# A change to a kernel

A Trainium2 kernel in raw Bass. Each change is traced through the code before it is run; then its result is given, and at the end why.

## The inputs

From the reference program:

~~~python
D_MODEL = 1024
BATCH = 1
SEQ = 256
DEPTH = 1
HEAD_DIM = 64
SCALE = HEAD_DIM ** -0.5
NSA_HEADS = 8
NSA_GROUPS = 2
NSA_HPG = NSA_HEADS // NSA_GROUPS
CMP_LEN = 32
CMP_STRIDE = 16
CMP_HIDDEN = 128
SEL_BLOCK = 64
SEL_TOPN = 8
WINDOW = 256
WIN_QBLOCK = 128
MOBA_HEADS = 4
MOBA_BLOCK = 256
MOBA_TOPK = 3
MEM_LEN = 256
MEM_HEADS = 4
GATHER_QCHUNK = 32
N_BRANCHES = 3
D_FF = -(-8 * D_MODEL // (3 * 256)) * 256
REL_BUCKETS = 32
REL_MAX_DIST = 128
N_BIAS_HEADS = NSA_HEADS + MOBA_HEADS
RMS_EPS = 1e-6
NEG_INF = -1e30
FORCE_SCORE = 1e4
NSA_Q_W = NSA_HEADS * HEAD_DIM
NSA_KV_W = NSA_GROUPS * HEAD_DIM
NSA_GATE_W = NSA_HEADS * 3
MOBA_W = MOBA_HEADS * HEAD_DIM
MEM_W = MEM_HEADS * HEAD_DIM
SPLIT_SIZES = (NSA_Q_W,) + (NSA_KV_W,) * 6 + (NSA_GATE_W,) + (MOBA_W,) * 3 + (MEM_W,) + (D_MODEL,) * N_BRANCHES
IN_WIDTH = sum(SPLIT_SIZES)
kernel_name = 'hybrid_nsa_moba_memory_block'
_drawn_inputs = setup_inputs
def setup_inputs(seed: int = 0) -> dict:
    key = jax.random.key(seed)
    ks = jax.random.split(key, 24)
    def nrm(k, shape, scale):
        return jax.random.normal(k, shape, jnp.float32) * scale
    def gain(k):
        return 1.0 + 0.05 * jax.random.normal(k, (DEPTH, D_MODEL), jnp.float32)
    return {
        'x': nrm(ks[0], (BATCH, SEQ, D_MODEL), 1.0),
        'mem': nrm(ks[1], (BATCH, MEM_LEN, D_MODEL), 1.0),
        'rel_bias': nrm(ks[2], (REL_BUCKETS, N_BIAS_HEADS), 0.1),
        'pre_mix_g': gain(ks[3]),
        'mem_norm_g': gain(ks[4]),
        'post_mix_g': gain(ks[5]),
        'w_in': nrm(ks[6], (DEPTH, D_MODEL, IN_WIDTH), D_MODEL ** -0.5),
        'cmp_pos_k': nrm(ks[7], (DEPTH, CMP_LEN, HEAD_DIM), 0.02),
        'cmp_w1_k': nrm(ks[8], (DEPTH, CMP_LEN * HEAD_DIM, CMP_HIDDEN), (CMP_LEN * HEAD_DIM) ** -0.5),
        'cmp_w2_k': nrm(ks[9], (DEPTH, CMP_HIDDEN, HEAD_DIM), CMP_HIDDEN ** -0.5),
        'cmp_pos_v': nrm(ks[10], (DEPTH, CMP_LEN, HEAD_DIM), 0.02),
        'cmp_w1_v': nrm(ks[11], (DEPTH, CMP_LEN * HEAD_DIM, CMP_HIDDEN), (CMP_LEN * HEAD_DIM) ** -0.5),
        'cmp_w2_v': nrm(ks[12], (DEPTH, CMP_HIDDEN, HEAD_DIM), CMP_HIDDEN ** -0.5),
        'w_mem_kv': nrm(ks[13], (DEPTH, D_MODEL, 2 * MEM_W), D_MODEL ** -0.5),
        'w_nsa_o': nrm(ks[14], (DEPTH, NSA_Q_W, D_MODEL), NSA_Q_W ** -0.5),
        'w_moba_o': nrm(ks[15], (DEPTH, MOBA_W, D_MODEL), MOBA_W ** -0.5),
        'w_mem_o': nrm(ks[16], (DEPTH, MEM_W, D_MODEL), MEM_W ** -0.5),
        'w_mix_out': nrm(ks[17], (DEPTH, D_MODEL, D_MODEL), D_MODEL ** -0.5),
        'pre_ffn_g': gain(ks[18]),
        'post_ffn_g': gain(ks[19]),
        'w_ffn_gate': nrm(ks[20], (DEPTH, D_MODEL, D_FF), D_MODEL ** -0.5),
        'w_ffn_up': nrm(ks[21], (DEPTH, D_MODEL, D_FF), D_MODEL ** -0.5),
        'w_ffn_down': nrm(ks[22], (DEPTH, D_FF, D_MODEL), D_FF ** -0.5),
    }
def setup_inputs(seed=0):
    import zlib
    import numpy as np
    out = dict(_drawn_inputs(seed))
    spreads = {}
    factors = {'mem_norm_g': 2.885, 'cmp_pos_k': 64.0, 'cmp_pos_v': 14.984, 'rel_bias': 3.505}
    for name, (base, spread) in spreads.items():
        noise = np.random.default_rng([zlib.crc32(name.encode()), seed]).standard_normal(out[name].shape)
        drawn = base * np.exp(spread * noise) if base else spread * noise
        out[name] = __import__('jax').numpy.asarray(drawn.astype(out[name].dtype))
    for name, factor in factors.items():
        out[name] = (out[name] * factor).astype(out[name].dtype)
    return out
~~~

## The kernel

This version passes the check below. Parts that the changes do not touch are left out, as marked.

~~~python
from contextlib import ExitStack
import concourse.bass as bass
from concourse import mybir
F32 = mybir.dt.float32
F32R = mybir.dt.float32r
ALU = mybir.AluOpType
ACT = mybir.ActivationFunctionType
AX = mybir.AxisListType.X
P = 128
SEQ = 256
TILES = SEQ // P
D = 1024
KD = D // P
HD = 64
SCALE = HD ** -0.5
NSA_H, GROUPS, HPG = 8, 2, 4
# ... lines 17 to 23 left out
KF = D_FF // P
# ... lines 25 to 29 left out
SLICE = 512
ATT_TAIL = ATT_W - 4 * SLICE
RAW, SUBS = 4, 4
AHEAD = SUBS - 1
B_ATT, B_MEMKV, B_TAIL, B_GATE, B_MOBA, B_MEM, B_GATE_NSA, B_NSA, B_MIX, B_GU, B_DOWN = 0, 4, 5, 6, 10, 12, 14, 16, 18, 20, 31
GU_BLOCKS, GU_W = 11, 256
U_GU, U_DOWN = 32, 54
UNITS = U_DOWN + 2 * KF // 4
V_GATE, V_MOBA, V_MEM, V_GATE_NSA, V_NSA, V_MIX, V_GU, V_DOWN = 24, 40, 42, 44, 52, 56, 2 * U_GU, 2 * U_DOWN
# ... lines 39 to 41 left out
QK_BATCHES = [("compress", 0), ("q", Q_NSA), ("q", Q_NSA + 2), ("k", K_SEL), ("q", Q_MOBA), ("k", K_MOBA), ("k", K_MEM), ("q", Q_MEM)]
QK_COMPRESS, QK_LAST = 0, 7
G_W, MASK_W = 384, 127
G_ROOM = 64
# ... lines 46 to 56 left out
                jobs.append((kind, h, Q_NSA + i, keys, h))
    return jobs
def ends_group(job):
    return job % 4 == 3
# ... lines 61 to 66 stand in the diff
    jobs = job_plan()
    xf = a["x"][0].rearrange("(t p) d -> p t d", p=P)
    memf = a["mem"][0].rearrange("(t p) d -> p t d", p=P)
    gxt, memt = a["gx"], a["memt"].rearrange("(k p) n -> p k n", p=P)
# ... lines 71 to 76 left out
    with ExitStack() as ctx:
        def sb(name, shape, dt=F32, stack=ctx):
            return stack.enter_context(nc.sbuf_tensor(name, shape, dt))
        def psum(name, shape):
            return ctx.enter_context(nc.psum_tensor(name, shape, F32))
        def sem(name):
            return ctx.enter_context(nc.semaphore(name))
# ... lines 84 to 95 stand in the diff
        eps = sb("eps", [P, 1])
        ssq = sb("ssq", [P, 8, TILES])
        part = sb("part", [P, 2, 2, TILES])
        rstd = sb("rstd", [P, 8, TILES])
        small = sb("small", [P, 48])
        with ExitStack() as s:
            memh = sb("memh", [P, KD, SEQ], F32R, s)
            with ExitStack() as early:
                memt0 = sb("memt0", [P, KD, SEQ], F32, early)
            meml = sb("meml", [P, KD, SEQ], F32R, s)
# ... lines 106 to 111 left out
        late = ExitStack()
# ... lines 113 to 147 left out
            jst = sb("jst", [P, 5, JOBS, TILES], F32, s)
        with late:
            ah = sb("ah", [P, KF, SEQ], F32R, late)
# ... lines 151 to 158 stand in the diff
        sbank = psum("sbank", [P, 2, 512])
        ptb = psum("ptb", [P, 512])
        ob = psum("ob", [P, 512])
        quad = [sbank[:, 0], sbank[:, 1], ptb[:], ob[:]]
        loaded = [sem(f"loaded{i}") for i in range(RAW)]
        hi_done = sem("hi_done")
        lo_done = sem("lo_done")
        mm_done = sem("mm_done")
        acc0_done = sem("acc0_done")
        ev = [sem("ev0"), sem("ev1")]
        xd, xsd, memd, memtd = sem("xd"), sem("xsd"), sem("memd"), sem("memtd")
        xtd = [sem(f"xtd{i}") for i in range(5)]
        constd = sem("constd")
        sub0d, sub2d = [sem(f"sub0d{i}") for i in range(2)], sem("sub2d")
        posd, biasd, cmpd, gpostd = sem("posd"), sem("biasd"), sem("cmpd"), sem("gpostd")
        grow_done, g_stored, tb_d = sem("grow_done"), sem("g_stored"), sem("tb_d")
        out_d = sem("out_d")
        zeroed = sem("zeroed")
        dve_c = sem("dve_c")
        ssq_done, root_done, rstd_done = sem("ssq_done"), sem("root_done"), sem("rstd_done")
        tp_done, th_done, tl_done = sem("tp_done"), sem("th_done"), sem("tl_done")
        eps_set, bias_row = sem("eps_set"), sem("bias_row")
        xh_done, xl_done, memh_done, meml_done = sem("xh_done"), sem("xl_done"), sem("memh_done"), sem("meml_done")
        tbc_done = sem("tbc_done")
        qk_pe, qk_ev = sem("qk_pe"), [sem("qk_ev0"), sem("qk_ev1")]
        cmp_pos, cmp_g, cmp_pe, cmp_dve, cmp_act = sem("cmp_pos"), sem("cmp_g"), sem("cmp_pe"), sem("cmp_dve"), sem("cmp_act")
        s_done, x_done, e_done, r_done, p_done = (sem("s_done"), sem("x_done"), sem("e_done"), sem("r_done"),
                                                  sem("p_done"))
        t_done, te_done, pv_done = sem("t_done"), sem("te_done"), sem("pv_done")
        oh_done, ol_done = sem("oh_done"), sem("ol_done")
# ... lines 189 to 197 stand in the diff
            return c - SLICE if c >= SLICE else 3 * SLICE + c
        def prob_cols(kind, t):
            if kind == "mem":
                return 256 * t, 256 * t + 256
            return (0, 128) if t == 0 else (128, 384)
        def turned_pairs(beta):
            kind, first = QK_BATCHES[beta]
            return (qt if kind == "q" else kt)[:, first:first + 2, :]
        def qk_bank(beta):
            bank = ob[:] if beta == QK_LAST else sbank[:, beta % 2]
            return bank.rearrange("p (a n) -> p a n", a=2)
        def compress_bank(kv):
            return (sbank[:, 0], ptb[:])[kv][:, 0:SEQ]
# ... lines 211 to 213 left out
        def half_rows(side):
            return slice(HD * side, HD * side + HD)
        def pair_queries(dst, src):
            return (dst.rearrange("p (i g d) -> p g i d", g=GROUPS, i=HPG),
# ... lines 218 to 242 stand in the diff
                else:
                    load.then_inc(loaded[1], 32)
            plain(2, w_in, 0, SLICE)
            plain(3, w_in, 4, SLICE)
            sp.dma_start(x0[:], xf).then_inc(xd, 16)
            def projection(b):
                w, c, width = (w_memkv, 0, SLICE) if b == B_MEMKV else \
                    (w_in, SLICE * min(b, B_MEMKV), ATT_TAIL if b == B_TAIL else SLICE)
                for half in range(2):
                    plain(2 * b + half, w, 4 * half, c, width)
            projection(2)
            sp.wait_ge(grow_done, 2)
            sp.dma_start(g_scratch, grow[:]).then_inc(g_stored, 16)
            sp.dma_start(memt0[:], memt).then_inc(memtd, 16)
            projection(3)
            sp.dma_start(mems[:], memf).then_inc(memd, 16)
            projection(B_MEMKV)
            sp.wait_ge(g_stored, 16)
            sp.dma_start(tb[:], bass.AP(g_scratch.tensor, 0, [[1, P], [G_W, BIAS_H], [1, SEQ]])).then_inc(tb_d, 16)
            projection(B_TAIL)
            u = 2 * B_GATE
            for gate_blocks, weights in (((2, 3, 4, 5), (w_moba, w_mem)), ((0, 1), ())):
# ... lines 265 to 268 left out
                for w in weights:
                    unit(u, u % RAW, [(raw[:, u % RAW, 2 * n:2 * n + 2, :], w[:, :, SLICE * n:SLICE * n + SLICE])
# ... lines 271 to 275 left out
            for n in range(2):
                for half in range(2):
                    plain(u, w_mix, 4 * half, SLICE * n)
                    u += 1
            def gate_up(i, j):
                for half in range(2):
                    u, slot = U_GU + 2 * i + half, (2 * j + half) % RAW
# ... lines 283 to 292 stand in the diff
                for c in (0, 2):
                    n, k = divmod(4 * j + c, KF)
                    cut.append((raw[:, u % RAW, c:c + 2, :], w_down[:, k:k + 2, SLICE * n:SLICE * n + SLICE]))
                unit(u, u % RAW, cut)
            for t in range(TILES):
                for n in range(2):
                    c = slice(SLICE * n, SLICE * n + SLICE)
                    sp.wait_ge(fin_done[n], t + 1)
                    sp.dma_start(outf[:, t, c], xs[:, t, c]).then_inc(out_d, 16)
            sp.wait_ge(out_d, 16 * 4)
        @block.gpsimd
        def _(pool):
# ... lines 305 to 313 left out
            pool.wait_ge(mm_done, 4)
# ... lines 315 to 323 left out
            for t, seen in ((0, 7), (1, NCMP)):
                src = tb[:, 0:NSA_H, 96 + P * t:97 + P * t]
# ... lines 326 to 330 left out
            for n, (kind, *_r) in enumerate(jobs):
                pool.wait_ge(r_done, n + 1)
                for t in range(TILES):
                    lo, hi = prob_cols(kind, t)
                    ins = nc.gpsimd.tensor_scalar(sx[:, n % 2, lo:hi], sx[:, n % 2, lo:hi], jst[:, 4, n, t:t + 1], 1.0,
                                                  ALU.mult, ALU.mult)
# ... lines 337 to 339 left out
            nc.gpsimd.dma_start(gpost[:], bass.AP(a["post_mix_g"].tensor, 0, [[0, P], [1, D]])).then_inc(gpostd, 16)
            for t in range(TILES):
                pool.wait_ge(ev[t], B_MIX + 2)
# ... lines 343 to 359 stand in the diff
                elif k in (4, 5):
                    act.wait_ge(sub2d, 16)
                else:
                    act.wait_ge(loaded[k // 4], 32)
                nc.scalar.activation(wh[:, k // 2, k % 2], raw[:, k // 4, k % 4], ACT.Copy).then_inc(hi_done, 1)
# ... lines 365 to 372 stand in the diff
                    act.wait_ge(acc0_done, b + 1)
                else:
                    act.wait_ge(mm_done, v_last + 1)
            def round_hi(r, j):
                act.wait_ge(tp_done, 4 * (r - 2) + j + 1)
                bank = quad[j]
                if r == 3:
                    t, k0 = j // 2, 4 * (j % 2)
                    for kk in range(4):
                        g = 2 * KD + k0 + kk
                        ins = nc.scalar.activation(xh[:, k0 + kk, P * t:P * t + P], bank[:, P * kk:P * kk + P], ACT.Copy,
                                                   scale=gcol[:, g:g + 1])
# ... lines 385 to 390 left out
            def x_hi(k):
                act.wait_ge(xtd[k if k < 2 else 1 + k // 2], 16)
                nc.scalar.activation(xh[:, k], xt0[:, k], ACT.Copy, scale=gcol[:, KD + k:KD + k + 1]).then_inc(xh_done, 1)
            def mem_hi(k):
                nc.scalar.activation(memh[:, k], memt0[:, k], ACT.Copy, scale=gcol[:, k:k + 1]).then_inc(memh_done, 1)
            def roots(i, t0=0, t1=TILES):
                nc.scalar.activation(small[:, 2 * i + t0:2 * i + t1], ssq[:, i, t0:t1], ACT.Sqrt, bias=eps[:],
                                     scale=1.0 / D).then_inc(root_done, 1)
# ... lines 399 to 402 left out
            def squares_of(i, src, t):
                nc.scalar.activation(src[:, t], src[:, t], ACT.Square, accum_out=ssq[:, i, t:t + 1]).then_inc(ssq_done, 1)
# ... lines 405 to 410 left out
            def evac_cols(b):
                v_last = 4 * b + 3
                hi_to(v_last + AHEAD)
                act.wait_ge(rstd_done, 2 if b >= B_MEMKV else 1)
                wait_block(b, 0, v_last)
                if b == B_MEMKV:
                    dst, i, w = kvm[:, 0, :], 0, SLICE
                else:
                    w, c = width(v_last), pat_col(SLICE * min(b, B_MEMKV))
                    dst, i = pat[:, 0, c:c + w], 1
                src = acc[:, b % 2, 0, 0:w]
                if b == B_ATT:
                    dst, src = pair_queries(dst, src)
# ... lines 424 to 428 left out
            def compress_input(kv):
                bank = compress_bank(kv)
                for g in range(GROUPS):
                    for jj in range(2):
                        src = bank[HD * g:HD * g + HD, jj:jj + 1]
# ... lines 434 to 466 left out
            nc.scalar.activation(gsig[:], pat[:, :, pat_col(C_GN):pat_col(C_GN) + 3 * NSA_H], ACT.Tanh,
                    scale=0.5).then_inc(cmp_act, 1)
# ... lines 469 to 476 left out
            def evac_gate(b, v_last):
                for t in range(TILES):
# ... lines 479 to 481 left out
                    nc.scalar.activation(gates[:, t, c:c + SLICE], acc[:, b % 2, t], ACT.Tanh,
                                         scale=rstd[:, 4, t:t + 1]).then_inc(ev[t], 1)
            def evac_pt(n):
# ... lines 485 to 487 left out
                nc.scalar.activation(turned[n % 6], ptb[:].rearrange("p (t q) -> p t q", t=2), ACT.Copy).then_inc(te_done, 1)
            def evac_o(n):
                if ends_group(n):
                    p, count = group_output(n)
                    act.wait_ge(pv_done, n // 4 + 1)
                    nc.scalar.activation(oh[:, p:p + count, :], ob[:, 0:256 * count].rearrange("p (a n) -> p a n", a=count),
                                         ACT.Copy).then_inc(oh_done, 1)
            for n in range(JOBS + 2):
                hi_to(V_GATE + n + AHEAD)
                if n == CMP_SLOT:
                    act.wait_ge(t_done, CMP_SLOT)
                    nc.scalar.activation(pct[:], ptb[:], ACT.Copy).then_inc(te_done, 1)
                if n < JOBS:
                    kind = jobs[n][0]
                    act.wait_ge(x_done, n + 1)
                    src = sbank if kind == "mem" else sx
                    if n >= 2:
                        act.wait_ge(t_done, t_count(n - 2))
                    for t in range(TILES):
                        lo, hic = prob_cols(kind, t)
# ... lines 508 to 521 left out
            hi_to(V_NSA - 1 + AHEAD)
            evac_gate(B_GATE_NSA + 1, V_NSA - 1)
            hi_to(V_NSA + 2 + AHEAD)
            for j in range(2):
                round_hi(2, j)
            hi_to(V_MIX + AHEAD)
            for j in range(2, 4):
                round_hi(2, j)
            nc.scalar.preload_act_table(ACT.Sqrt)
            def squares(i, n, t, b, v_last):
# ... lines 532 to 538 stand in the diff
                squares(0, 0, t, B_MIX, V_MIX + 3)
            hi_to(V_MIX + 7)
            squares(0, 1, 0, B_MIX + 1, V_MIX + 7)
            act.wait_ge(sum_done, 1)
            roots(2, 0, 1)
            hi_to(V_GU + 1)
            round_hi(3, 0)
            hi_to(V_GU + 2)
# ... lines 547 to 550 left out
            hi_to(V_GU + 3)
            for j in (2, 3):
                round_hi(3, j)
            hi_to(V_GU + AHEAD + 3)
            for n in range(2):
                act.wait_ge(x1_done[n], 2)
            for t in range(TILES):
                nc.scalar.activation(yb[:, t], xs[:, t], ACT.Square, accum_out=ssq[:, 3, t:t + 1]).then_inc(ssq_done, 1)
            act.wait_ge(ssq_done, 6)
# ... lines 560 to 594 stand in the diff
                hi_to(v_last + AHEAD)
                for t in range(TILES):
                    squares(1, n, t, B_DOWN + n, v_last)
                    if n:
                        act.wait_ge(sum_done, 3 + t)
                        roots(4, t, t + 1)
# ... lines 601 to 611 stand in the diff
                                        ALU.subtract).then_inc(lo_done, 1)
# ... lines 613 to 619 stand in the diff
                chain[0] += 1
                ins.then_inc(dve_c, 1)
                dve.wait_ge(dve_c, chain[0])
            def wait_block(b, t, v_last):
                if t == 0:
                    dve.wait_ge(acc0_done, b + 1)
                else:
                    dve.wait_ge(mm_done, v_last + 1)
            def round_lo(r, j):
                dve.wait_ge(th_done, 4 * (r - 2) + j + 1)
                bank = quad[j]
                if r == 3:
                    t, k0 = j // 2, 4 * (j % 2)
                    for kk in range(4):
# ... lines 634 to 644 left out
            def x_lo(k):
                dve.wait_ge(xh_done, k + 1)
                nc.vector.scalar_tensor_tensor(xl[:, k], xt0[:, k], gcol[:, KD + k:KD + k + 1], xh[:, k].bitcast(F32),
                                               ALU.mult, ALU.subtract).then_inc(xl_done, 1)
            def mem_lo(k):
                dve.wait_ge(memh_done, k + 1)
                nc.vector.scalar_tensor_tensor(meml[:, k], memt0[:, k], gcol[:, k:k + 1], memh[:, k].bitcast(F32),
                                               ALU.mult, ALU.subtract).then_inc(meml_done, 1)
            nc.vector.memset(eps[:], EPS).then_inc(eps_set, 1)
            def reciprocals(i, slot):
                nc.vector.reciprocal(rstd[:, slot, :], small[:, 2 * i:2 * i + 2]).then_inc(rstd_done, 1)
# ... lines 656 to 660 left out
            nc.vector.tensor_scalar(grow[:, MASK_W:MASK_W + SEQ], ob[0:BIAS_H, 0:SEQ], 1.0 / SCALE, None,
                                    ALU.mult).then_inc(grow_done, 1)
            nc.vector.memset(grow[:, 0:MASK_W], MASKED / SCALE)
            nc.vector.memset(grow[:, MASK_W + SEQ:G_W], 0.0).then_inc(grow_done, 1)
# ... lines 665 to 674 left out
            def evac_cols(b):
# ... lines 676 to 678 left out
                if b == B_MEMKV:
                    dst, i, w = kvm[:, 1, :], 0, SLICE
                else:
                    w, c = width(v_last), pat_col(SLICE * min(b, B_MEMKV))
                    dst, i = pat[:, 1, c:c + w], 1
                src = acc[:, b % 2, 1, 0:w]
                if b == B_ATT:
                    dst, src = pair_queries(dst, src)
                nc.vector.tensor_scalar(dst, src, rstd[:, i, 1:2], None, ALU.mult).then_inc(ev[1], 1)
            def compress_input_v():
                bank = compress_bank(1)
                dve.wait_ge(qk_pe, QK_COMPRESS + 1)
                for g in range(GROUPS):
                    for jj in range(2):
                        src = bank[HD * g:HD * g + HD, jj:jj + 1]
# ... lines 694 to 783 left out
            for n in range(JOBS + 2):
                if n < JOBS:
# ... lines 786 to 789 left out
                    else:
                        if n >= 2:
                            dve.wait_ge(t_done, t_count(n - 2))
                        for t in range(TILES):
                            c0, c1 = prob_cols(kind, t)
                            nc.vector.tensor_tensor(sx[:, n % 2, c0:c1], sbank[:, n % 2, c0:c1], tb[:, bh, c1 - c0 - 1::-1],
                                    ALU.add).then_inc(dve_c, 1)
# ... lines 797 to 804 left out
                    nc.vector.tensor_scalar(jst[:, 1, n, :], jst[:, 0, n, :], -SCALE, None, ALU.mult).then_inc(x_done, 1)
# ... lines 806 to 810 left out
                if n < JOBS:
                    dve.wait_ge(e_done, n + 1)
                    if kind in ("sel", "win"):
                        link(nc.vector.reciprocal(jst[:, 3, n, :], jst[:, 2, n, :]))
                        nc.vector.tensor_tensor(jst[:, 4, n, :], jst[:, 3, n, :], gview[:, :, h, 1 if kind == "sel" else 2],
                                ALU.mult).then_inc(r_done, 1)
                    else:
                        nc.vector.reciprocal(jst[:, 4, n, :], jst[:, 2, n, :]).then_inc(r_done, 1)
                if n == CMP_SLOT - 2:
# ... lines 820 to 824 left out
                    for t in range(TILES):
                        f8 = cst[:, 3, NSA_H * t:NSA_H * t + NSA_H]
                        ins = nc.vector.scalar_tensor_tensor(
                            pcz[:, t].rearrange("p g i c -> p (g i) c")[:, :, 0:NCMP], xc[:, t, :, 0:NCMP], row_any[:, t:t + 1],
                            bass.AP(f8.tensor, f8.offset, [f8.ap[0], [1, NSA_H], [0, NCMP]]), ALU.mult, ALU.mult)
                    ins.then_inc(cmp_dve, 1)
                if n >= 2 and ends_group(n - 2):
                    p, count = group_output(n - 2)
                    dve.wait_ge(oh_done, (n - 2) // 4 + 1)
                    nc.vector.tensor_tensor(ol[:, p:p + count, :], ob[:, 0:256 * count].rearrange("p (a n) -> p a n", a=count),
                                            oh[:, p:p + count, :].bitcast(F32), ALU.subtract).then_inc(ol_done, 1)
            merge(B_NSA)
            lo_to(V_NSA + 2 + AHEAD)
            for j in range(2):
                round_lo(2, j)
            merge(B_NSA + 1)
            lo_to(V_MIX + AHEAD)
            for j in range(2, 4):
# ... lines 843 to 850 stand in the diff
                                        ALU.add).then_inc(sum_done, 1)
            def norm(t, root_count, slot, c):
                dve.wait_ge(root_done, root_count)
                nc.vector.reciprocal(rstd[:, slot, t:t + 1], small[:, c + t:c + t + 1]).then_inc(rstd_done, 1)
                dve.wait_ge(rstd_done, root_count)
            def add_residual(i, t, n, slot, signal):
                cols = slice(SLICE * n, SLICE * n + SLICE)
                dve.wait_ge(ev[t], B_MIX + 1 + 2 * i + n)
                nc.vector.scalar_tensor_tensor(xs[:, t, cols], yb[:, t, cols], rstd[:, slot, t:t + 1], xs[:, t, cols],
                                               ALU.mult, ALU.add).then_inc(signal[n], 1)
            dve.wait_ge(gpostd, 16)
            dve.wait_ge(xsd, 16)
            lo_to(V_MIX + 3 + AHEAD)
# ... lines 864 to 873 left out
            lo_to(V_GU + 2)
# ... lines 875 to 879 left out
            lo_to(V_GU + 3)
            add_residual(0, 1, 1, 2, x1_done)
            for j in (2, 3):
                round_lo(3, j)
            lo_to(V_GU + AHEAD + 3)
            dve.wait_ge(root_done, 5)
# ... lines 886 to 916 stand in the diff
                gain(1, 0, t, B_DOWN)
            lo_to(V_DOWN + 21)
            for t in range(TILES):
# ... lines 920 to 924 left out
        @block.tensor
        def _(pe):
            def product(bank, h, l, k, t, slot, s, w, first, last):
                c = slice(P * t, P * t + P)
                nc.tensor.matmul(bank[:, 0:w], h[:, k, c], wh[:, slot, s, 0:w], start=first, stop=False)
                nc.tensor.matmul(bank[:, 0:w], h[:, k, c], wl[:, slot, s, 0:w], start=False, stop=False)
                return nc.tensor.matmul(bank[:, 0:w], l[:, k, c], wh[:, slot, s, 0:w], start=False, stop=last)
            def sub(v, slot, parity, h, l, k0, w, first, last):
                pe.wait_ge(lo_done, v + 1 + SUBS)
                for t in range(TILES):
                    for s in range(2):
                        ins = product(acc[:, parity, t], h, l, k0 + s, t, slot, s, w,
                                      first and s == 0, last and s == 1)
                    if t == 0 and last:
                        ins.then_inc(acc0_done, 1)
                ins.then_inc(mm_done, 1)
            def free_acc(b):
                if b < 2:
                    return
                for t in range(TILES):
                    pe.wait_ge(ev[t], b - 1)
# ... lines 946 to 953 left out
            def first_block(after):
                for k in range(PIECES):
                    slot, s = k // 2, k % 2
                    pe.wait_ge(hi_done, k + 1)
# ... lines 958 to 960 left out
                    pe.wait_ge(lo_done, k + 1)
# ... lines 962 to 988 left out
            def transpose_bank(r, j, src):
                bank = quad[j]
                if r == 3:
                    t, k0 = j // 2, 4 * (j % 2)
# ... lines 993 to 1006 left out
            def qk_batch(beta, blocks_ready, sources):
# ... lines 1008 to 1017 left out
                for i, src in enumerate(sources):
                    dst = compress_bank(i) if beta == QK_COMPRESS else qk_bank(beta)[:, i]
# ... lines 1020 to 1174 left out
            for n in range(2):
                v, b = V_NSA + 2 * n, B_NSA + n
                free_acc(b)
                sub(v, v % SUBS, b % 2, oh, ol, 4, SLICE, True, False)
# ... lines 1179 to 1182 left out
                sub(v + 1, (v + 1) % SUBS, b % 2, oh, ol, 6, SLICE, False, True)
            whole_block(B_MIX, V_MIX, 4, xh, xl, ready=lambda i: pe.wait_ge(tl_done, i + 1),
                        after={0: [lambda: merged_banks(2, 4)]})
            free_acc(B_MIX + 1)
# ... lines 1187 to 1224 stand in the diff
    dist = np.arange(SEQ)
    exact = BUCKETS // 2
    safe = np.maximum(dist, 1).astype(np.float32)
# ... lines 1228 to 1260 left out
~~~

## The check

Each version is built for the chip and then run in the instruction-level simulator with its race detector on. The run must end, and the outputs must be finite and agree with the reference within bounds. A version can fail by a data race, a semaphore race, a deadlock, NaN or inf, wrong values, a read of memory that it has not written, or a refusal by the build. The simulator fills memory that was never written with NaN and refuses most reads of bytes that still belong to an earlier tile. The race detector takes semaphore waits and drains, with what follows from them, as order. Queue order serves between TensorE's matmuls and transposes, except in the row-tile case below; on another engine it does not order a compute instruction's write after an earlier compute instruction's read, whatever the distance. It also counts as data races, when nothing orders them, two engines on one PSUM bank and 32-partition quadrant, reads included; two matmuls from different row tiles of one tiling mode into one bank and quadrant; and two Pool instructions in which different Q7 cores both read or both write the same 16 partitions, the cores being counted from each operand's start partition. A wait on an engine's compute instruction covers its earlier compute instructions. Most reads of SBUF or PSUM bytes last written under another tensor's name are refused, padding included.

## Change 1, to the kernel above

~~~diff
--- before.py
+++ after.py
@@ -61,6 +61,15 @@
 CMP_SLOT = 4
 def t_count(job):
     return job + 1 if job < CMP_SLOT - 1 else job + 2
+def unit_of(v):
+    w = v - V_GU
+    if 4 <= w < 4 * GU_BLOCKS:
+        return U_GU + w // 4 * 2 + w % 2, w % 4 // 2
+    return v // 2, v % 2
+def is_features(v):
+    return 4 <= v - V_GU < 4 * GU_BLOCKS
+def holds_features(u):
+    return not isinstance(u, int) or U_GU + 2 <= u < U_DOWN
 def look_ahead(n):
     return AHEAD - 1 if n < 6 else AHEAD
 def build_layer(nc, a, out, g_scratch):
@@ -84,12 +93,12 @@
         raw = sb("raw", [P, RAW, 4, SLICE])
         wh = sb("wh", [P, SUBS, 2, SLICE], F32R)
         wl = sb("wl", [P, SUBS, 2, SLICE], F32R)
-        xh = sb("xh", [P, KD, SEQ], F32R)
         with ExitStack() as early:
-            gx = sb("gx", [P, G_ROOM + KD * SEQ], F32, early)
+            gx = sb("gx", [P, G_ROOM + KD * 2 * SEQ], F32, early)
         sb("gains", [P, G_ROOM])
-        xl = sb("xl", [P, KD, SEQ], F32R)
-        gcol, xt0 = gx[:, 0:3 * KD], gx[:, G_ROOM:].rearrange("p (k n) -> p k n", k=KD)
+        xlh = sb("xlh", [P, KD, 2, SEQ], F32R)
+        xl, xh = xlh[:, :, 0, :], xlh[:, :, 1, :]
+        gcol, xt0 = gx[:, 0:3 * KD], gx[:, G_ROOM:].rearrange("p (k h n) -> p k h n", k=KD, h=2)[:, :, 0, :]
         const0 = sb("const0", [P, P + TILES + GROUPS * NCMP])
         add_groups = const0[:, P + TILES:]
         ident, row_any = const0[:, 0:P], const0[:, P:P + TILES]
@@ -151,8 +160,9 @@
             al = sb("al", [P, KF, SEQ], F32R, late)
             yb = sb("yb", [P, TILES, D], F32, late)
             tmp = sb("tmp", [P, TILES, SLICE], F32, late)
-            silu = sb("silu", [P, TILES, GU_W], F32, late)
-            act_tok = sb("act_tok", [P, TILES, GU_W], F32, late)
+            glu = sb("glu", [P, TILES, 2, GU_W], F32, late)
+            silu, act_tok = glu[:, :, 0, :], glu[:, :, 1, :]
+            rowr = sb("rowr", [P, SEQ], F32, late)
             xs = sb("xs", [P, TILES, D], F32, late)
             gpost = sb("gpost", [P, D], F32, late)
         acc = psum("acc", [P, 2, TILES, 512])
@@ -189,9 +199,19 @@
         silu_done, prod_done, at_done, ah_done, al_done = (sem("silu_done"), sem("prod_done"), sem("at_done"),
                                                            sem("ah_done"), sem("al_done"))
         y_done, m_done = sem("y_done"), sem("m_done")
+        rowr_pe, rowr_done, gate_done = sem("rowr_pe"), sem("rowr_done"), sem("gate_done")
+        copy_done, halves_done = sem("copy_done"), sem("halves_done")
         x1_done, fin_done = [sem("x1_done0"), sem("x1_done1")], [sem("fin_done0"), sem("fin_done1")]
         sq_done, sum_done, scaled = sem("sq_done"), sem("sum_done"), sem("scaled")
         block = ctx.enter_context(nc.Block())
+        def x_columns(k0, k1):
+            return gxt[:, G_ROOM + SEQ * k0:G_ROOM + SEQ * k1].rearrange("p (k n) -> p k n", n=SEQ)
+        def raw_part(slot, part, features):
+            if features:
+                return raw[:, slot].rearrange("p k (g c n) -> p k g c n", g=2, c=2)[:, :, :, part, :]
+            return raw[:, slot, 2 * part:2 * part + 2, :]
+        def part_of(tile, slot):
+            return tile[:, slot].rearrange("p a (b g n) -> p (a b) g n", b=2, g=2)
         def width(v):
             return ATT_TAIL if v // 4 == B_TAIL else SLICE
         def pat_col(c):
@@ -218,25 +238,24 @@
                     src.rearrange("p (g i d) -> p g i d", g=GROUPS, i=HPG))
         @block.sync
         def _(sp):
-            def free_slot(u):
+            def free_slot(u, half):
                 if isinstance(u, int) and u < RAW:
                     return
                 d = u - RAW
-                sp.wait_ge(lo_done, 4 * d + 4 if isinstance(d, int) and d < 2 else 2 * d + 6)
+                freed_at = 4 * d + 4 if isinstance(d, int) and d < 2 else 2 * d + (7 if holds_features(d) and half == 0 else 6)
+                sp.wait_ge(lo_done, freed_at)
             def unit(u, slot, parts):
-                free_slot(u)
+                free_slot(u, slot % 2)
                 for dst, src in parts:
                     sp.dma_start(dst, src).then_inc(loaded[slot], 32 // len(parts))
             def plain(u, src, k0, c0, w=SLICE):
                 unit(u, u % RAW, [(raw[:, u % RAW, :, 0:w], src[:, k0:k0 + 4, c0:c0 + w])])
-            def x_columns(k0, k1):
-                return slice(G_ROOM + SEQ * k0, G_ROOM + SEQ * k1)
             for s in range(2):
                 sp.dma_start(raw[:, 0, s], w_in[:, s, 0:SLICE]).then_inc(sub0d[s], 16)
             sp.dma_start(raw[:, 0, 2:4], w_in[:, 2:4, 0:SLICE]).then_inc(loaded[0], 32)
             for half in range(2):
                 k = 4 + 2 * half
-                sp.dma_start(gx[:, x_columns(k, k + 2)], gxt[:, x_columns(k, k + 2)]).then_inc(xtd[3 + half], 16)
+                sp.dma_start(xt0[:, k:k + 2], x_columns(k, k + 2)).then_inc(xtd[3 + half], 16)
                 load = sp.dma_start(raw[:, 1, 2 * half:2 * half + 2], w_in[:, k:k + 2, 0:SLICE])
                 if half == 0:
                     load.then_inc(sub2d, 16)
@@ -283,10 +302,11 @@
                     unit(u, slot, [(raw[:, slot, :, GU_W * c:GU_W * c + GU_W],
                                     w[:, 4 * half:4 * half + 4, bass.ds(i * GU_W, GU_W)])
                                    for c, w in enumerate((w_gate, w_up))])
-            gate_up(0, 0)
-            with nc.sync.Fori(0, (GU_BLOCKS - 1) // 2) as it:
+            for i in range(3):
+                gate_up(i, i % 2)
+            with nc.sync.Fori(0, (GU_BLOCKS - 3) // 2) as it:
                 for j in range(2):
-                    gate_up(it * 2 + (1 + j), 1 - j)
+                    gate_up(it * 2 + (3 + j), 1 - j)
             for j in range(2 * KF // 4):
                 u = U_DOWN + j
                 cut = []
@@ -343,17 +363,18 @@
             nc.gpsimd.dma_start(gpost[:], bass.AP(a["post_ffn_g"].tensor, 0, [[0, P], [1, D]])).then_inc(gpostd, 16)
         @block.scalar
         def _(act):
-            for i, (k0, k1) in enumerate(((0, 1), (1, 2), (2, 4))):
-                cols = slice(G_ROOM + SEQ * k0 if k0 else 0, G_ROOM + SEQ * k1)
-                nc.scalar.dma_start(gx[:, cols], gxt[:, cols]).then_inc(xtd[i], 16)
+            nc.scalar.dma_start(gx[:, 0:G_ROOM + SEQ], gxt[:, 0:G_ROOM + SEQ]).then_inc(xtd[0], 16)
+            for i, (k0, k1) in ((1, (1, 2)), (2, (2, 4))):
+                nc.scalar.dma_start(xt0[:, k0:k1], x_columns(k0, k1)).then_inc(xtd[i], 16)
             nc.scalar.preload_act_table(ACT.Sqrt)
             split = [0]
-            def hi(v, slot, half, w, first_load):
+            def hi(v, k, slot, part, w, first_load, features):
                 act.wait_ge(loaded[slot], first_load)
                 if not (isinstance(v, int) and v < SUBS):
                     act.wait_ge(mm_done, v - SUBS + 1)
-                k = (2 * slot + half) % SUBS
-                nc.scalar.activation(wh[:, k, :, 0:w], raw[:, slot, 2 * half:2 * half + 2, 0:w], ACT.Copy).then_inc(hi_done, 1)
+                src = raw_part(slot, part, features)
+                dst = part_of(wh, k) if features else wh[:, k, :, 0:w]
+                nc.scalar.activation(dst, src if features else src[:, :, 0:w], ACT.Copy).then_inc(hi_done, 1)
             def first_hi(k):
                 if k < 2:
                     act.wait_ge(sub0d[k], 16)
@@ -365,8 +386,8 @@
             def hi_to(v_end):
                 while split[0] <= min(v_end, 2 * UNITS - 1):
                     v = split[0]
-                    u = v // 2
-                    hi(v, u % RAW, v % 2, width(v), 32 * (u // RAW + 1))
+                    u = unit_of(v)[0]
+                    hi(v, v % SUBS, u % RAW, unit_of(v)[1], width(v), 32 * (u // RAW + 1), is_features(v))
                     split[0] += 1
             def wait_block(b, t, v_last):
                 if t == 0:
@@ -532,7 +553,7 @@
                 wait_block(b, t, v_last)
                 if n:
                     act.wait_ge(sq_done, 4 * i + 2)
-                nc.scalar.activation(tmp[:, t], acc[:, b % 2, t], ACT.Square,
+                nc.scalar.activation(tmp[:, t], acc[:, b % 2, t], ACT.Square, scale=rstd[:, 3, t:t + 1] if i else 1.0,
                         accum_out=part[:, i, n, t:t + 1]).then_inc(sq_done, 1)
             hi_to(V_MIX + 3 + AHEAD)
             for t in range(TILES):
@@ -560,35 +581,61 @@
             roots(3)
             nc.scalar.preload_act_table(ACT.Silu)
             def ffn_hi(i, j, s):
+                block, w = divmod(AHEAD + s, 4)
+                parity = (j + block) % 2
                 v = V_GU + AHEAD + s + 4 * i
-                vj = AHEAD + s + 4 * j
-                hi(v, (vj // 2) % RAW, vj % 2, SLICE, ((V_GU + vj) // 2 // RAW + 1) * 32 + (i - j) * 16)
-            def ffn_ah(i):
-                act.wait_ge(at_done, i + 1)
-                nc.scalar.activation(ah[:, bass.ds(i * 2, 2), :], ptb[:], ACT.Copy).then_inc(ah_done, 1)
-            def ffn_act(i, j, first):
-                for s in range(4):
-                    if not first:
-                        ffn_hi(i, j, s)
-                    if s == 2 and not first:
-                        ffn_ah(i - 1)
+                hi(v, w % SUBS, 2 * parity + w % 2, w // 2, SLICE, (U_GU // RAW + 1) * 32 + (i + (block - parity)) * 16, True)
+            def silu_tokens():
                 for t in range(TILES):
                     if t == 0:
-                        act.wait_ge(acc0_done, i + (B_GU + 1))
+                        act.wait_ge(acc0_done, B_GU + 1)
                     else:
-                        act.wait_ge(mm_done, i * 4 + (V_GU + 4))
-                    if not first:
-                        act.wait_ge(prod_done, i * 2 + (t - 1))
-                    nc.scalar.activation(silu[:, t], acc[:, j % 2, t, 0:GU_W], ACT.Silu,
-                            scale=rstd[:, 3, t:t + 1]).then_inc(silu_done, 1)
+                        act.wait_ge(mm_done, V_GU + 4)
+                    nc.scalar.activation(silu[:, t], acc[:, B_GU % 2, t, 0:GU_W], ACT.Silu,
+                                         scale=rstd[:, 3, t:t + 1]).then_inc(silu_done, 1)
+            def ah_turned():
+                act.wait_ge(at_done, 1)
+                nc.scalar.activation(ah[:, 0:2, :], ptb[:], ACT.Copy).then_inc(ah_done, 1)
+            def second_halves(i, c):
+                act.wait_ge(mm_done, i * 4 + (V_GU + 2 * c + 2))
+                if not isinstance(i, int) or i > 1:
+                    act.wait_ge(al_done, 2 * i + (c - 2))
+                nc.scalar.activation(glu[:, c], acc[:, 1 - c, :, SEQ:2 * SEQ], ACT.Copy).then_inc(copy_done, 1)
+            def silu_features(i, c):
+                act.wait_ge(gate_done, 2 * i + (c - 1))
+                nc.scalar.activation(silu[:, c], silu[:, c], ACT.Silu).then_inc(silu_done, 1)
+            def ah_features(i, c):
+                act.wait_ge(prod_done, 2 * i + (c + 1))
+                nc.scalar.activation(ah[:, bass.ds(i * 2 + c, 1), :], act_tok[:, c:c + 1], ACT.Copy).then_inc(ah_done, 1)
+            def ffn_act(i, j):
+                for s in range(4):
+                    block, c = (i - 1, 1) if s < 2 else (i, 0)
+                    if s % 2 == 0:
+                        second_halves(block, c)
+                    ffn_hi(i, j, s)
+                    (silu_features, ah_features)[s % 2](block, c)
             act.wait_ge(rstd_done, 5)
-            ffn_act(0, 0, True)
-            with nc.scalar.Fori(0, (GU_BLOCKS - 1) // 2) as it:
+            silu_tokens()
+            hi_to(V_GU + 4 + AHEAD + 1)
+            act.wait_ge(rowr_pe, 1)
+            nc.scalar.activation(rowr[:], sbank[:, 0, 0:SEQ], ACT.Copy).then_inc(rowr_done, 1)
+            ah_turned()
+            second_halves(1, 0)
+            hi_to(V_GU + 4 + AHEAD + 2)
+            silu_features(1, 0)
+            hi_to(V_GU + 4 + AHEAD + 3)
+            ah_features(1, 0)
+            ffn_act(2, 0)
+            with nc.scalar.Fori(0, (GU_BLOCKS - 3) // 2) as it:
                 for j in range(2):
-                    ffn_act(it * 2 + (1 + j), 1 - j, False)
+                    ffn_act(it * 2 + (3 + j), 1 - j)
             split[0] = V_GU + 4 * GU_BLOCKS + AHEAD
+            second_halves(GU_BLOCKS - 1, 1)
+            hi_to(V_DOWN + AHEAD)
+            silu_features(GU_BLOCKS - 1, 1)
+            hi_to(V_DOWN + 1 + AHEAD)
+            ah_features(GU_BLOCKS - 1, 1)
             hi_to(V_DOWN + 2 + AHEAD)
-            ffn_ah(GU_BLOCKS - 1)
             nc.scalar.preload_act_table(ACT.Sqrt)
             for n in range(2):
                 v_last = V_DOWN + 11 * n + 10
@@ -601,11 +648,14 @@
         @block.vector
         def _(dve):
             split = [0]
-            def lo(v, slot, half, w):
+            def lo(v, k, slot, part, w, features):
                 dve.wait_ge(hi_done, v + 1 + SUBS)
-                k = (2 * slot + half) % SUBS
-                nc.vector.tensor_tensor(wl[:, k, :, 0:w], raw[:, slot, 2 * half:2 * half + 2, 0:w],
-                                        wh[:, k, :, 0:w].bitcast(F32), ALU.subtract).then_inc(lo_done, 1)
+                src = raw_part(slot, part, features)
+                if features:
+                    nc.vector.tensor_tensor(part_of(wl, k), src, part_of(wh, k).bitcast(F32), ALU.subtract).then_inc(lo_done, 1)
+                else:
+                    nc.vector.tensor_tensor(wl[:, k, :, 0:w], src[:, :, 0:w], wh[:, k, :, 0:w].bitcast(F32),
+                                            ALU.subtract).then_inc(lo_done, 1)
             def first_lo(k):
                 dve.wait_ge(hi_done, k + 1)
                 nc.vector.tensor_tensor(wl[:, k // 2, k % 2], raw[:, k // 4, k % 4], wh[:, k // 2, k % 2].bitcast(F32),
@@ -613,7 +663,7 @@
             def lo_to(v_end):
                 while split[0] <= min(v_end, 2 * UNITS - 1):
                     v = split[0]
-                    lo(v, v // 2 % RAW, v % 2, width(v))
+                    lo(v, v % SUBS, unit_of(v)[0] % RAW, unit_of(v)[1], width(v), is_features(v))
                     split[0] += 1
             chain = [0]
             def link(ins):
@@ -843,8 +893,11 @@
                 round_lo(2, j)
             def gain(i, n, t, b0):
                 dve.wait_ge(sq_done, 4 * i + 2 * n + t + 1)
-                nc.vector.tensor_tensor(yb[:, t, SLICE * n:SLICE * n + SLICE], acc[:, (b0 + n) % 2, t],
-                                        gpost[:, SLICE * n:SLICE * n + SLICE], ALU.mult).then_inc(ev[t], 1)
+                y, bank, g = yb[:, t, SLICE * n:SLICE * n + SLICE], acc[:, (b0 + n) % 2, t], gpost[:, SLICE * n:SLICE * n + SLICE]
+                if i:
+                    nc.vector.scalar_tensor_tensor(y, bank, rstd[:, 3, t:t + 1], g, ALU.mult, ALU.mult).then_inc(ev[t], 1)
+                else:
+                    nc.vector.tensor_tensor(y, bank, g, ALU.mult).then_inc(ev[t], 1)
             def sum_halves(i, t):
                 dve.wait_ge(sq_done, 4 * i + 2 + t + 1)
                 nc.vector.tensor_tensor(ssq[:, 2 * i + 2, t:t + 1], part[:, i, 0, t:t + 1], part[:, i, 1, t:t + 1],
@@ -886,31 +939,55 @@
             reciprocals(3, 3)
             dve.wait_ge(rstd_done, 5)
             def ffn_lo(i, j, s):
-                vj = AHEAD + s + 4 * j
-                lo(V_GU + AHEAD + s + 4 * i, (vj // 2) % RAW, vj % 2, SLICE)
-            def ffn_al(i):
-                dve.wait_ge(ah_done, i + 1)
-                nc.vector.tensor_tensor(al[:, bass.ds(i * 2, 2), :], ptb[:].rearrange("p (k n) -> p k n", k=2),
-                                        ah[:, bass.ds(i * 2, 2), :].bitcast(F32), ALU.subtract).then_inc(al_done, 1)
-            def ffn_dve(i, j, first):
+                block, w = divmod(AHEAD + s, 4)
+                lo(V_GU + AHEAD + s + 4 * i, w % SUBS, 2 * ((j + block) % 2) + w % 2, w // 2, SLICE, True)
+            def products_tokens():
+                for t in range(TILES):
+                    dve.wait_ge(silu_done, t + 1)
+                    nc.vector.tensor_tensor(act_tok[:, t], acc[:, B_GU % 2, t, GU_W:2 * GU_W], silu[:, t],
+                                            ALU.mult).then_inc(prod_done, 1)
+            def al_turned():
+                dve.wait_ge(ah_done, 1)
+                nc.vector.tensor_tensor(al[:, 0:2, :], ptb[:].rearrange("p (k n) -> p k n", k=2),
+                                        ah[:, 0:2, :].bitcast(F32), ALU.subtract).then_inc(al_done, 1)
+            def sums_features(i, c):
+                dve.wait_ge(copy_done, 2 * i + (c - 1))
+                nc.vector.tensor_tensor(glu[:, c], acc[:, 1 - c, :, 0:SEQ], glu[:, c], ALU.add).then_inc(halves_done, 1)
+                dve.wait_ge(halves_done, 2 * i + (c - 1))
+                nc.vector.tensor_tensor(silu[:, c], silu[:, c], rowr[:], ALU.mult).then_inc(gate_done, 1)
+            def products_features(i, c):
+                dve.wait_ge(silu_done, 2 * i + (c + 1))
+                nc.vector.tensor_tensor(act_tok[:, c], act_tok[:, c], silu[:, c], ALU.mult).then_inc(prod_done, 1)
+            def al_features(i, c):
+                dve.wait_ge(ah_done, 2 * i + c)
+                nc.vector.tensor_tensor(al[:, bass.ds(i * 2 + c, 1), :], act_tok[:, c:c + 1], ah[:, bass.ds(i * 2 + c, 1), :].bitcast(F32),
+                                        ALU.subtract).then_inc(al_done, 1)
+            def ffn_dve(i, j):
                 for s in range(4):
-                    if not first:
-                        ffn_lo(i, j, s)
-                    if s == 2 and not first:
-                        ffn_al(i - 1)
-                for t in range(TILES):
-                    dve.wait_ge(silu_done, i * 2 + (t + 1))
-                    if not first:
-                        dve.wait_ge(at_done, i)
-                    nc.vector.scalar_tensor_tensor(act_tok[:, t], acc[:, j % 2, t, GU_W:2 * GU_W], rstd[:, 3, t:t + 1],
-                                                   silu[:, t], ALU.mult, ALU.mult).then_inc(prod_done, 1)
-            ffn_dve(0, 0, True)
-            with nc.vector.Fori(0, (GU_BLOCKS - 1) // 2) as it:
+                    block, c = (i - 1, 1) if s < 2 else (i, 0)
+                    if s % 2 == 0:
+                        sums_features(block, c)
+                    ffn_lo(i, j, s)
+                    (products_features, al_features)[s % 2](block, c)
+            products_tokens()
+            lo_to(V_GU + 4 + AHEAD + 1)
+            al_turned()
+            dve.wait_ge(rowr_done, 1)
+            sums_features(1, 0)
+            lo_to(V_GU + 4 + AHEAD + 2)
+            products_features(1, 0)
+            lo_to(V_GU + 4 + AHEAD + 3)
+            al_features(1, 0)
+            ffn_dve(2, 0)
+            with nc.vector.Fori(0, (GU_BLOCKS - 3) // 2) as it:
                 for j in range(2):
-                    ffn_dve(it * 2 + (1 + j), 1 - j, False)
+                    ffn_dve(it * 2 + (3 + j), 1 - j)
             split[0] = V_GU + 4 * GU_BLOCKS + AHEAD
-            lo_to(V_DOWN + 2 + AHEAD)
-            ffn_al(GU_BLOCKS - 1)
+            sums_features(GU_BLOCKS - 1, 1)
+            lo_to(V_DOWN + AHEAD)
+            products_features(GU_BLOCKS - 1, 1)
+            lo_to(V_DOWN + 1 + AHEAD)
+            al_features(GU_BLOCKS - 1, 1)
             dve.wait_ge(gpostd, 32)
             lo_to(V_DOWN + 10 + AHEAD)
             for t in range(TILES):
@@ -1187,38 +1264,54 @@
             by_tiles(B_MIX + 1, V_MIX + 4, 4, xh, xl, 0, after={(1, 2): [lambda: new_x_bank(0, 0), lambda: new_x_bank(0, 1)]})
             free_acc(B_GU)
             by_tiles(B_GU, V_GU, 4, xh, xl, 0, ready=4, after={(0, 2): [lambda: new_x_bank(1, 0)], (0, 3): [lambda: new_x_bank(1, 1)]})
+            def features_sub(v, slot, c, half):
+                pe.wait_ge(lo_done, v + 1 + SUBS)
+                h, l = part_of(wh, slot), part_of(wl, slot)
+                for gu in range(2):
+                    for kk in range(4):
+                        k = 4 * half + kk
+                        nc.tensor.matmul(acc[:, 1 - c, gu], h[:, kk, gu], xlh[:, k].rearrange("p h n -> p (h n)"),
+                                         start=(k == 0), stop=False)
+                        ins = nc.tensor.matmul(acc[:, 1 - c, gu, SEQ:2 * SEQ], l[:, kk, gu], xh[:, k], start=False, stop=(k == KD - 1))
+                ins.then_inc(mm_done, 1)
             def ffn_body(i, j, first):
-                if first:
-                    free_acc(B_GU + 1)
-                else:
-                    pe.wait_ge(prod_done, i * 2 - 2)
                 for s in range(4):
-                    sub(i * 4 + (V_GU + s), s, j, xh, xl, 2 * s, SLICE, s == 0, s == 3)
-                    if s == 1:
-                        ffn_turn_at(i)
-            def ffn_turn_at(i):
-                pe.wait_ge(prod_done, i * 2)
-                if not isinstance(i, int) or i > 1:
-                    pe.wait_ge(al_done, i - 1)
-                for kk in range(2):
-                    for t in range(TILES):
-                        ins = nc.tensor.transpose(ptb[:, 256 * kk + P * t:256 * kk + P * t + P],
-                                                  act_tok[:, t, P * kk:P * kk + P], ident)
-                ins.then_inc(at_done, 1)
+                    if first and s == 0:
+                        free_acc(B_GU + 1)
+                    elif first and s == 2:
+                        pe.wait_ge(prod_done, 2)
+                    elif s % 2 == 0:
+                        pe.wait_ge(halves_done, 2 * i + (s // 2 - 3))
+                    slot = s
+                    features_sub(i * 4 + (V_GU + s), slot, s // 2, s % 2)
+                    if first and s == 0:
+                        pe.wait_ge(rstd_done, 5)
+                        for t in range(TILES):
+                            r = rstd[:, 3, t:t + 1]
+                            ins = nc.tensor.transpose(sbank[:, 0, P * t:P * t + P],
+                                                      bass.AP(r.tensor, r.offset, [r.ap[0], [0, P]]), ident)
+                        ins.then_inc(rowr_pe, 1)
+                    if first and s == 1:
+                        pe.wait_ge(prod_done, 2)
+                        for kk in range(2):
+                            for t in range(TILES):
+                                ins = nc.tensor.transpose(ptb[:, 256 * kk + P * t:256 * kk + P * t + P],
+                                                          act_tok[:, t, P * kk:P * kk + P], ident)
+                        ins.then_inc(at_done, 1)
             ffn_body(1, 1, True)
             ffn_body(2, 0, False)
             with nc.tensor.Fori(0, (GU_BLOCKS - 3) // 2) as it:
                 for j in range(2):
                     ffn_body(it * 2 + (3 + j), 1 - j, False)
             for n in range(2):
-                pe.wait_ge(prod_done, 2 * (GU_BLOCKS - 1 + n))
+                pe.wait_ge(halves_done, 2 * (GU_BLOCKS - 1) - 1 + n)
+                if n == 0:
+                    pe.wait_ge(al_done, 2 * (GU_BLOCKS - 1) - 1)
                 for i in range(11 if n == 0 else 8):
                     v = V_DOWN + 11 * n + i
+                    if n == 0 and i == 10:
+                        pe.wait_ge(al_done, 2 * (GU_BLOCKS - 1) + 1)
                     sub(v, v % SUBS, (B_DOWN + n) % 2, ah, al, 2 * i, SLICE, i == 0, i == 10)
-                    if n == 0 and i == 1:
-                        ffn_turn_at(GU_BLOCKS)
-                    if n == 0 and i == 8:
-                        pe.wait_ge(al_done, GU_BLOCKS)
             by_tiles(B_DOWN + 1, V_DOWN + 19, 3, ah, al, 16, first=False)
 def bucket_onehot():
     import numpy as np
~~~

### Trace

1. Inventory, in diff order.
 - `unit_of` maps sub v to its raw unit and part; `is_features` and `holds_features` tell whether a sub or a raw unit is feature-major.
 - `xh` and `xl` become views of `xlh`; `gx` doubles and `xt0` is strided.
 - `glu` holds `silu` and `act_tok`; `rowr` is new (1 KiB).
 - New semaphores: `rowr_pe`, `rowr_done`, `gate_done`, `copy_done`, `halves_done`. New helpers: `raw_part`, `part_of`; `x_columns` moves out of the sync section and now returns a view of `gxt`.
 - Sync: `free_slot` thresholds, x loads, three peeled `gate_up` calls, four loop trips.
 - Scalar: x loads, `hi` signature, `squares` scale, feature-major FFN.
 - Vector: `lo`, `gain` scale, feature-major FFN.
 - Tensor: `features_sub` replaces `sub` for blocks 1..10; the rowr transposes and the down-projection waits are new.

2. Does the x aliasing hold? `xt0` takes h=0 of `gx[:, G_ROOM:]` with a pitch of 512 elements per k. `xl = xlh[:, :, 0, :]` sits at the same bytes after `gains`, and `xh` sits on the h=1 gaps, which no load fills. `x_lo` reads and writes `xt0[:, k]` and `xl[:, k]` at equal addresses, element by element. The first load, `gx[:, 0:G_ROOM+SEQ]`, covers the gains and k=0; the rest go through `xt0[:, k0:k1]`, with `gxt` read at matching columns. Every k is loaded, so this closes.

3. Is a raw slot freed in time? Block i, half h is unit 32+2i+h, read last by v = 64+4i+2+h, whose lo makes `lo_done` 71+4i+h. `freed_at` for h=0 is 2d+7 = 71+4i; for h=1 it is 2d+6 = 72+4i. Units 32 and 33 keep 2d+6: 70 and 72. Down units j=0..3 have d = 50..53, still below `U_DOWN`, so they get the feature threshold. The loop gives i = 3..10 with j = 1,0,..., matching slot (2i+h)%4. The counts agree exactly.

4. Loads seen by hi. `ffn_hi(2,0,0)`: block 0, w=3, parity 0, slot 1, part 1, v=75, threshold 288+32 = 320. Unit 37 needs 32*(37//4+1) = 320. `ffn_hi(2,0,1)`: block 1, w=0, parity 1, slot 2, threshold 288+(2+0)*16 = 320; unit 38 needs 320. The last loop trip, i=10, s=3, gives v=110, block 11, w=2. That is past the features, yet it is treated as features with part 1. Is it the wrong data?

5. Following i=10 on: s=0 is v=107 (block 10, w=3), right. s=1,2,3 are v=108,109,110, which are `V_DOWN`, +1, +2. By `unit_of` they are units 54, 54, 55 with parts 0, 1, 0 in the plain layout. `ffn_hi` gives parity 1: w=0 slot 2 part 0; w=1 slot 3 part 0; w=2 slot 2 part 1, all permuted by `raw_part(..., True)`. Unit 54%4 = 2 and 55%4 = 3. Sub 109 should be slot 2 rows 2:4, but it takes slot 3. Does the loop really reach i=10?

6. Trips are `(GU_BLOCKS - 3) // 2` = 4, with `ffn_act(it*2 + (3+j), 1-j)`, so i = 3..10. After it, `split[0] = V_GU + 4*GU_BLOCKS + AHEAD` = 111, confirming that 108..110 were split in the loop. Sub 109 therefore holds slot 3's permuted rows where the down product with `ah` k = 2, 3 wants unit 54's second half. Sub 108 also interleaves: `raw_part` takes columns 0:128 and 256:384 of all four k, and `sub` multiplies `wh[:, slot, s, 0:512]` as if it were row s. These are wrong weights unless the down weights are arranged to match, and `cut` loads them plainly as `w_down[:, k:k+2, SLICE*n:...]`. This is a wrong-value fault, provided the run ends.

7. Do the accumulators obey order? `features_sub` writes `acc[:, 1-c, gu]`: c=0 uses parity 1 and c=1 uses parity 0. The first write into parity 0 waits `prod_done` 2. Later ones wait `halves_done` 2i + s//2 - 3: for i=2, 1 then 2; for i=10, 17 then 18. `sums_features(i,c)` raises it to 2i+c-1, so each wait names the previous block's same c. The k=0 matmul with start covers all 512 columns; the low product then adds columns 256:512. ScalarE's copy of a bank precedes VectorE's read by `copy_done` 2i+c-1. No bank is shared at once.

8. Is `glu` reuse ordered? `second_halves(i,c)` waits `al_done` 2i+c-2, which is `al_features(i-1,c)`. For block 1, `ah_turned` has waited `at_done`, and the transposes waited `prod_done` 2. The in-place gate step waits `halves_done`. The product waits `silu_done` 2i+c+1 = 2 + 2(i-1) + c + 1. `rowr` is written behind `rowr_pe` and read behind `rowr_done`. These close.

9. Could the FFN pipeline itself stall? At block 1, ScalarE splits 71 and 72, the latter waiting `mm_done` 69 from sub 68. `second_halves(1,0)` waits `mm_done` 70 from sub 69. Then v=73 waits `mm_done` 70. TensorE's i=2 waits `halves_done` 1, which follows. At the end, `second_halves(10,1)` waits `mm_done` 108, all subs to 107. The down product waits `halves_done` 19 and `al_done` 19, both reached, and at i=10 it waits `al_done` 21, the last increment. It flows this far.

10. Which waits belonged to the removed `sub` calls? `sub` did two things: `ins.then_inc(acc0_done, 1)` when t==0 and last, and the `mm_done` increment. `features_sub` ends with `ins.then_inc(mm_done, 1)` only. `silu_tokens` waits `acc0_done` at `B_GU + 1` = 21, met by blocks 0..20. Blocks 21..30 now add nothing.

11. Who waits later? `squares(1, n, t, B_DOWN + n, v_last)` calls `wait_block(b, t, v_last)`, and for t=0 that is `act.wait_ge(acc0_done, b + 1)`, so 32 with b=31. After the down block's i=10 sub, `acc0_done` is 21+1 = 22. The block that follows supplies at most its own increment, 23. `by_tiles` is left out, but a surplus of nine is at odds with one count per block, which `b + 1` relies on.

12. Consequence: ScalarE stops at `squares(1,0,0,...)`. `sq_done` stays at 4, so VectorE's `gain(1,0,0,B_DOWN)` waits for 5, `fin_done` never rises, and sync waits forever before `outf` is stored. The values of step 6 never reach an output.

13. Forecast: nothing before the down projection was found to race. The wrong down weights are finite and need a finished run to be seen. The missing ten `acc0_done` increments stop every schedule, so a hang is met first.

Verdict before the run: it deadlocks (chance of passing: 3 in 100).

### Result

The version failed with a data race.

~~~text
RaceCondition: Single-core race (core 0)
WRITE(raw) without proper synchronization with prior op READ(raw) which is Activation instruction #342, but this WRITE is only synchronized with Activation instructions through #340. The current op is SDMA packets on HWDGE queue of SP (qSPDynamicHW) engines 0,1,2,3,4,5,6,7,8,9,10,11,12,13,14,15 (#96 on engine 0).
Prior Instruction I-1114 : ACT Activation wait:S[mm_done]>=R[Activation_tmp_1111] out=[dt.float32r@wh_set+2048:[[4096, 128], [1, 1024]]] in=[dt.float32@raw_set+4224:[[8192, 128], [256, 8], [1, 128]], 0, 1, 0] func=ActivationFunctionType.Copy  update:S[hi_done]++1
Current Instruction I-226 :  SP DMACopy wait:S[lo_done]>=114 out=[dt.float32@raw_set+4096:[[8192, 128], [512, 2], [1, 512]]] in=[dt.float32@in_w_ffn_down_set+2097152:[[1024, 128], [131072, 2], [1, 512]]] queue=qSPDynamicHW mode=Copy oob_is_err=True cce_op=AluOpType.bypass single_packet=False ant_dge_precooked=True  update:S[loaded2]+=16
~~~

## Trying a fix

Step 6 found it: `ffn_hi` splits v=110 as features, reading slot 2 part 1 (raw+4224) instead of unit 55. SP's load into raw+4096 waits `lo_done` 114, covering v=109 only. Splits 108..110 need the plain layout. Steps 10 and 11 hold: ten `acc0_done` increments are also owed.

~~~diff
--- before.py
+++ after.py
@@ -582,4 +582,6 @@
             nc.scalar.preload_act_table(ACT.Silu)
             def ffn_hi(i, j, s):
+                if isinstance(i, int):
+                    return hi_to(V_GU + AHEAD + s + 4 * i)
                 block, w = divmod(AHEAD + s, 4)
                 parity = (j + block) % 2
@@ -627,8 +629,10 @@
             ah_features(1, 0)
             ffn_act(2, 0)
-            with nc.scalar.Fori(0, (GU_BLOCKS - 3) // 2) as it:
+            with nc.scalar.Fori(0, (GU_BLOCKS - 5) // 2) as it:
                 for j in range(2):
                     ffn_act(it * 2 + (3 + j), 1 - j)
-            split[0] = V_GU + 4 * GU_BLOCKS + AHEAD
+            split[0] = V_GU + 4 * (GU_BLOCKS - 2) + AHEAD
+            for i in (GU_BLOCKS - 2, GU_BLOCKS - 1):
+                ffn_act(i, i % 2)
             second_halves(GU_BLOCKS - 1, 1)
             hi_to(V_DOWN + AHEAD)
@@ -940,4 +944,6 @@
             dve.wait_ge(rstd_done, 5)
             def ffn_lo(i, j, s):
+                if isinstance(i, int):
+                    return lo_to(V_GU + AHEAD + s + 4 * i)
                 block, w = divmod(AHEAD + s, 4)
                 lo(V_GU + AHEAD + s + 4 * i, w % SUBS, 2 * ((j + block) % 2) + w % 2, w // 2, SLICE, True)
@@ -980,8 +986,10 @@
             al_features(1, 0)
             ffn_dve(2, 0)
-            with nc.vector.Fori(0, (GU_BLOCKS - 3) // 2) as it:
+            with nc.vector.Fori(0, (GU_BLOCKS - 5) // 2) as it:
                 for j in range(2):
                     ffn_dve(it * 2 + (3 + j), 1 - j)
-            split[0] = V_GU + 4 * GU_BLOCKS + AHEAD
+            split[0] = V_GU + 4 * (GU_BLOCKS - 2) + AHEAD
+            for i in (GU_BLOCKS - 2, GU_BLOCKS - 1):
+                ffn_dve(i, i % 2)
             sums_features(GU_BLOCKS - 1, 1)
             lo_to(V_DOWN + AHEAD)
@@ -1274,4 +1282,6 @@
                                          start=(k == 0), stop=False)
                         ins = nc.tensor.matmul(acc[:, 1 - c, gu, SEQ:2 * SEQ], l[:, kk, gu], xh[:, k], start=False, stop=(k == KD - 1))
+                    if gu == 0 and c and half:
+                        ins.then_inc(acc0_done, 1)
                 ins.then_inc(mm_done, 1)
             def ffn_body(i, j, first):
~~~

Loops cover blocks 3 to 8; blocks 9 and 10 are peeled, so `hi_to` and `lo_to` pick unit, part and layout for v=103 to 110 and end at 111. Slot 2 is then read last by v=109, matching 114. `acc0_done` reaches 31 before the down block and 32 with it, which clears the hang. The remaining risk is a wrong value or race after the down projection, where no run has reached yet and some lines are left out. Chance of passing: 83 in 100.

The patched version passed the check.

The pass confirms that the peeled blocks 9 and 10 with the added `acc0_done` increments satisfy the check; the patched version was not run on a chip. The patch cures both faults by mapping and count, adds no wait, and keeps the feature-major layout. It gives up one rolled loop trip on ScalarE and VectorE. The `acc0_done` hunk was not tested alone, so the run does not isolate it.

## Why change 1 failed

The Trainium skill's DMA page says that the DMA engines themselves wait on no semaphore; any wait is made by the issuing sequencer before dispatch. Here the only wait that could keep the load of unit 58 behind ScalarE's read is SP's wait on `lo_done`, and it does not reach that read. Before the change, `(vj // 2) % RAW` ran correctly from gate/up into the down units and sent the last look-ahead split to slot 3.

The second fault falls under another rule: a wait for a count is met only if that many increments are issued, and `b + 1` assumes one per block.

A chip would be harmed by the first fault. The load may overwrite bytes still being read, and subs 108 to 110 hold wrong weights even without a collision.

The trace in hindsight. Steps 5 and 6 reached the faulty lines, "w=2 slot 2 part 1", but treated them only as wrong values. The slot and part that the try credits to step 6 stand in step 5, and neither step found the race. Step 3 checked slot reuse for gate/up reads and `d = 50..53`, then closed with "The counts agree exactly". It never tried unit 58, d=54, whose wait of 114 is one below the 115 of the v=110 lo. Step 13's "nothing before the down projection was found to race" rested on that gap; both numbers were computable from `free_slot` and `lo`.

The missing increments of steps 10 to 12 are real by the printed code, and the patched version adds them with `ins.then_inc(acc0_done, 1)`. Ranking the hang first was the error. Unit 58's load issues once `lo_done` is 114, while the wait for 32 comes only in `squares`, after the down block. No run showed the hang itself.

To carry over. When a peeled or rolled loop looks ahead into the next phase and the read order of a ring buffer changes, map each spilled index of the last trip to its slot and layout, and compare it with the wait that frees that slot for the next load. A misdirected read can be a race as well as a wrong value: v=110 read slot 2 past the count that frees it, while v=109's read of slot 3 is covered by the wait for 116 before unit 59's load.
